# A change to a kernel

A Trainium2 kernel in raw Bass. Each change is traced through the code before it is run; then its result is given, and at the end why.

## The inputs

From the reference program:

~~~python
D_MODEL = 1024
BATCH = 1
SEQ = 512
DEPTH = 2
CHUNK = 64
N_META = 16
D_FF = 2816
N_BRANCH = 3
BRANCH_W = 512
RW_HEADS = 8
RW_HEAD = 64
RW_LORA_W = 64
RW_LORA_A = 64
RW_LORA_G = 128
RW_COLS = 3 * BRANCH_W + RW_LORA_W + RW_LORA_A + RW_LORA_G
RW_GN_EPS = 64e-5
ML_HEADS = 4
ML_HEAD = 128
ML_CONV = 4
ML_CHUNK = 64
ML_COLS = 4 * BRANCH_W + 2 * ML_HEADS
DSA_HEADS = 8
DSA_HEAD = 64
DSA_LATENT = 128
IDX_HEADS = 8
IDX_HEAD = 64
TOPK_MAX = 256
QBLOCK = 128
DSA_COLS = BRANCH_W + DSA_LATENT + IDX_HEADS * IDX_HEAD + IDX_HEAD + IDX_HEADS
GATE_COLS = N_BRANCH * D_MODEL
N_IN = RW_COLS + ML_COLS + DSA_COLS + GATE_COLS
NORM_EPS = 1e-6
kernel_name = "hybrid_rwkv7_mlstm_dsa_macaron_encoder"
_drawn_inputs = setup_inputs
def setup_inputs(seed: int = 0) -> dict:
    key = jax.random.key(seed)
    ks = iter(jax.random.split(key, 32))
    f32 = jnp.float32
    def nrm(shape, scale):
        return jax.random.normal(next(ks), shape, f32) * scale
    return {
        "x": nrm((BATCH, SEQ, D_MODEL), 1.0),
        "meta_tokens": nrm((N_META, D_MODEL), 1.0),
        "norm_gain": 1.0 + nrm((DEPTH, 6, D_MODEL), 0.02),
        "ffn_w_in": nrm((DEPTH, 2, D_MODEL, 2 * D_FF), D_MODEL ** -0.5),
        "ffn_w_out": nrm((DEPTH, 2, D_FF, D_MODEL), D_FF ** -0.5),
        "w_in": nrm((DEPTH, D_MODEL, N_IN), D_MODEL ** -0.5),
        "rw_mu": jax.random.uniform(next(ks), (DEPTH, RW_COLS), f32),
        "rw_w0": jnp.linspace(-6.5, -1.5, BRANCH_W, dtype=f32) + nrm((DEPTH, BRANCH_W), 0.1),
        "rw_w_up": nrm((DEPTH, RW_LORA_W, BRANCH_W), RW_LORA_W ** -0.5),
        "rw_a0": nrm((DEPTH, BRANCH_W), 0.1),
        "rw_a_up": nrm((DEPTH, RW_LORA_A, BRANCH_W), RW_LORA_A ** -0.5),
        "rw_g_up": nrm((DEPTH, RW_LORA_G, BRANCH_W), RW_LORA_G ** -0.5),
        "rw_k_k": 0.85 + nrm((DEPTH, BRANCH_W), 0.02),
        "rw_k_a": 1.0 + nrm((DEPTH, BRANCH_W), 0.02),
        "rw_r_k": nrm((DEPTH, RW_HEADS, RW_HEAD), 0.1),
        "rw_gn_gain": 1.0 + nrm((DEPTH, BRANCH_W), 0.02),
        "rw_gn_bias": nrm((DEPTH, BRANCH_W), 0.02),
        "ml_conv_w": nrm((DEPTH, ML_CONV, 2 * BRANCH_W), ML_CONV ** -0.5),
        "ml_conv_b": nrm((DEPTH, 2 * BRANCH_W), 0.02),
        "ml_i_bias": nrm((DEPTH, ML_HEADS), 0.1),
        "ml_f_bias": jnp.linspace(3.0, 6.0, ML_HEADS, dtype=f32) + nrm((DEPTH, ML_HEADS), 0.1),
        "ml_norm_gain": 1.0 + nrm((DEPTH, BRANCH_W), 0.02),
        "dsa_kv_norm": 1.0 + nrm((DEPTH, DSA_LATENT), 0.02),
        "dsa_w_uk": nrm((DEPTH, DSA_HEADS, DSA_HEAD, DSA_LATENT), DSA_HEAD ** -0.5),
        "dsa_w_uv": nrm((DEPTH, DSA_HEADS, DSA_LATENT, DSA_HEAD), DSA_LATENT ** -0.5),
        "w_branch": nrm((DEPTH, N_BRANCH, BRANCH_W, D_MODEL), BRANCH_W ** -0.5),
        "w_out": nrm((DEPTH, D_MODEL, D_MODEL), D_MODEL ** -0.5),
    }
def setup_inputs(seed=0):
    import zlib
    import numpy as np
    out = dict(_drawn_inputs(seed))
    spreads = {}
    factors = {'rw_k_k': 3.073,
     'rw_gn_gain': 2.938,
     'ml_conv_b': 2.812,
     'ml_i_bias': 64.0,
     'ml_norm_gain': 2.836,
     'dsa_kv_norm': 3.766}
    for name, (base, spread) in spreads.items():
        noise = np.random.default_rng([zlib.crc32(name.encode()), seed]).standard_normal(out[name].shape)
        drawn = base * np.exp(spread * noise) if base else spread * noise
        out[name] = __import__('jax').numpy.asarray(drawn.astype(out[name].dtype))
    for name, factor in factors.items():
        out[name] = (out[name] * factor).astype(out[name].dtype)
    return out
~~~

## The kernel

This version passes the check below. Parts that the changes do not touch are left out, as marked.

~~~python
import math
from contextlib import ExitStack
import numpy as np
import concourse.bass as bass
from concourse import mybir
F32 = mybir.dt.float32
F32R = mybir.dt.float32r
ALU = mybir.AluOpType
ACT = mybir.ActivationFunctionType
AX = mybir.AxisListType.X
ds = bass.ds
P = 128
D_MODEL, SEQ, N_META, DEPTH, D_FF = 1024, 512, 16, 2, 2816
T = SEQ + N_META
H2 = T // 2
KD = D_MODEL // P
KF = D_FF // P
BW = 512
RW_COLS, ML_COLS = 1792, 2056
C_IG = RW_COLS + 2048
C_DSA = RW_COLS + ML_COLS
# ... lines 22 to 24 left out
EPS = 1e-6
# ... lines 26 to 33 left out
G_NORM, G_CONVW, G_CONVB, G_MU, G_W0, G_A0, G_KK, G_KA, G_RK, G_GG, G_GB, G_MLN, G_KVN = (
    0, 48, 80, 88, 102, 106, 110, 114, 118, 122, 126, 130, 134)
G_END = 135
# ... lines 37 to 40 left out
QT = [(0, N_META)] + [(N_META + P * j, P) for j in range(SEQ // P)]
ST_ = [(s, min(P, T - s)) for s in range(0, T, P)]
class Chain:
    def __init__(self, eng, s):
        self.eng, self.s, self.n, self.base = eng, s, 0, 0
# ... lines 46 to 50 left out
        self.start, self.per = self.n, per
# ... lines 52 to 56 left out
def build_program(nc, x, meta_tokens, norm_gain, ffn_w_in, ffn_w_out, w_in, rw_mu, rw_w0, rw_w_up,
# ... lines 58 to 61 left out
    with ctx:
# ... lines 63 to 67 left out
        def S(name):
            if name not in named:
                named[name] = sem(name)
            return named[name]
        def sb(stack, name, shape, dt=F32):
            names[name] = names.get(name, 0) + 1
            return stack.enter_context(nc.sbuf_tensor(f"{name}_{names[name]}", shape, dt))
        PS = ctx.enter_context(nc.psum_tensor("PS", [P, 8, 512], F32))
        h = sb(ctx, "h", [P, KD, T])
        fo = sb(ctx, "fo", [P, KD, T])
        uh = sb(ctx, "u_high", [P, KD, T], F32R)
        ul = sb(ctx, "u_low", [P, KD, T], F32R)
        ident = sb(ctx, "ident", [P, P])
# ... lines 81 to 86 left out
        prm = sb(ctx, "prm", [P, G_END])
        rs = sb(ctx, "rs", [P, T])
        dve_own, act_own, pool_own, pe_own = sem("dve_own"), sem("act_own"), sem("pool_own"), sem("pe_own")
        landed = [sem(f"weights_landed{i}") for i in range(4)]
# ... lines 91 to 97 left out
            return (sb(st, "W", [P, 2, units, P]), sb(st, "W_high", [P, 2, units, P], F32R),
                    sb(st, "W_low", [P, 2, units, P], F32R))
        def exact(dst, wh, wl, xh, xl, first, final):
            nc.tensor.matmul(dst, wh, xh, start=first, stop=False)
            nc.tensor.matmul(dst, wh, xl, start=False, stop=False)
            return nc.tensor.matmul(dst, wl, xh, start=False, stop=final)
# ... lines 104 to 113 left out
        def clear():
            with nc.Block() as block:
                @block.sync
                def _(sp):
                    numbers = [s.num for s in sems]
                    assert numbers == list(range(numbers[0], numbers[0] + len(numbers)))
                    sp.sem_clear(range(numbers[0], numbers[-1] + 1))
# ... lines 121 to 137 left out
        def halves(ap):
            return ap.rearrange("p (a n) -> p a n", a=2)
# ... lines 140 to 143 left out
                def _(sp):
                    sp.dma_start(xt[0:N_META, 0, :], meta_tokens).then_inc(loaded, 16)
                    for j in range(4):
                        sp.dma_start(xt[:, 1 + j, :], x[0, j * P:(j + 1) * P, :]).then_inc(loaded, 16)
# ... lines 148 to 192 left out
                def _(v):
                    for f in range(KD):
                        v.wait_ge(ev["pe_to_dve"], f + 1)
                        b = 2 * (f % 4)
                        nc.vector.tensor_copy(h[:, f, 0:400], PS[:, b, 0:400])
                        nc.vector.tensor_copy(h[:, f, 400:T], PS[:, b + 1, 0:T - 400]).then_inc(ev["dve_to_pe"], 1)
# ... lines 199 to 226 left out
                def _(pe):
                    pe.wait_ge(loaded, 13 * 16)
                    nc.tensor.transpose(PS[:, 0, 0:G_MU], pa[0:G_MU, :], ident[0:G_MU, 0:G_MU])
                    n = G_END - G_MU
                    nc.tensor.transpose(PS[:, 0, G_MU:G_END], pb[0:n, :], ident[0:n, 0:n]
                                        ).then_inc(ev["pe_to_dve"], 1)
                @block.vector
                def _(v):
                    v.wait_ge(ev["pe_to_dve"], 1)
                    nc.vector.tensor_copy(prm[:], PS[:, 0, 0:G_END]).then_inc(dve_own, 1)
# ... lines 237 to 242 left out
                self.diag = sb(st, "diag", [P, len(ST_), P])
# ... lines 244 to 355 left out
                def _(act):
                    norms.scalar(act)
                @block.tensor
                def _(pe):
                    norms.tensor(pe)
                @block.vector
                def _(v):
                    norms.vector(v)
                @block.gpsimd
                def _(g):
                    norms.gpsimd(g)
# ... lines 367 to 377 left out
                        sp.sem_inc(S("split"), 2)
# ... lines 379 to 385 left out
                    def _(g):
                        norms.gpsimd(g)
                        with g.Fori(0, NI) as i:
                            for s in range(4):
                                low_part(g, 4 * i + s, W, WH, WL, s % 2, KD)
# ... lines 391 to 436 left out
        def phase_ffn_out(hh, hl, l, which):
            with ExitStack() as st:
                KH = KF // 2
# ... lines 440 to 442 left out
                with nc.Block() as block:
                    @block.sync
                    def _(sp):
                        sp.sem_inc(S("split"), 2)
# ... lines 447 to 454 left out
                    def _(g):
                        with g.Fori(0, NI) as i:
                            for s in range(4):
                                low_part(g, 4 * i + s, W, WH, WL, s % 2, KH)
                    @block.scalar
                    def _(act):
                        with act.Fori(0, NI) as i:
                            for s in range(4):
                                high_part(act, 4 * i + s, 32 * i + 16 * (s // 2) + 16, W, WH, s % 2, KH)
                    @block.tensor
                    def _(pe):
                        pe.sem_inc(tile_done, 2)
                        pe.sem_inc(dve_evac, 2)
                        with pe.Fori(0, NI) as i:
                            for s in range(4):
# ... lines 470 to 472 left out
                                for k in range(KH):
                                    for a in range(2):
                                        half = slice(a * H2, (a + 1) * H2)
# ... lines 476 to 488 left out
        def phase_proj(pj, tok, w, xh, xl, l, c0, n, small_too, post=None, pre=None):
            with ExitStack() as st:
                W, WH, WL = weight_buffers(st, KD + 1)
                wv = w[ds(l, 1)].rearrange("a (k p) n -> p (a k) n", p=P)
# ... lines 493 to 498 left out
                with nc.Block() as block:
                    @block.sync
                    def _(sp):
                        sp.sem_inc(S("split"), 2)
# ... lines 503 to 540 left out
                    def _(pe):
# ... lines 542 to 545 left out
                        def tile(t, s, weights):
                            pe.wait_ge(S("split"), t + 3)
                            pe.wait_ge(dve_evac, t + 1)
                            for k in range(KD):
                                for a in range(2):
                                    half = slice(a * H2, (a + 1) * H2)
# ... lines 552 to 589 left out
        def phase_merge(y_of, mh, ml, l, st):
            acc = sb(st, "acc", [P, 3, T])
            gt = sb(st, "gt", [P, 3, T])
            W, WH, WL = weight_buffers(st, KD)
            WB = sb(st, "W_branch", [P, 2, 3 * BW // P, P])
            wv = w_in[ds(l, 1)].rearrange("a (k p) n -> p (a k) n", p=P)
            wb = w_branch[ds(l, 1)].rearrange("a g (k p) n -> p (a g k) n", p=P)
            NI = KD // 2
            with nc.Block() as block:
                @block.sync
                def _(sp):
                    sp.sem_inc(S("split"), 2)
# ... lines 602 to 614 left out
                def _(g):
                    with g.Fori(0, NI) as i:
                        for s in range(6):
                            low_part(g, 6 * i + s, W, WH, WL, s % 2, KD)
# ... lines 619 to 632 left out
                def _(pe):
# ... lines 634 to 636 left out
                    with pe.Fori(0, NI) as i:
                        for m in range(2):
                            for s in range(3):
# ... lines 640 to 644 left out
                                for k in range(KD):
                                    for a in range(2):
                                        half = slice(a * H2, (a + 1) * H2)
# ... lines 648 to 686 left out
        def phase_end(st):
            ot = sb(st, "ot", [P, 4, D_MODEL])
# ... lines 689 to 702 left out
                def _(v):
                    for n in range(8):
                        v.wait_ge(ev["pe_to_dve"], n + 1)
                        nc.vector.tensor_copy(ot[:, n // 2, (n % 2) * 512:(n % 2) * 512 + 512], PS[:, n % 4, :]
                                              ).then_inc(ev["dve_to_pe"], 1)
                @block.sync
                def _(sp):
                    for j in range(4):
                        sp.wait_ge(ev["dve_to_pe"], 2 * j + 2)
                        sp.dma_start(out[0, j * P:(j + 1) * P, :], ot[:, j, :]).then_inc(stored, 16)
                    sp.wait_ge(stored, 64)
        def phase_rwkv(pj, tok, y_of, l, st):
# ... lines 715 to 741 left out
                def _(sp):
                    for dst, src in ((lora[0:64], rw_w_up), (lora[64:P], rw_a_up), (gup[:], rw_g_up)):
                        sp.dma_start(dst, src[ds(l, 1)].rearrange("a k n -> (a k) n")).then_inc(loaded, 16)
# ... lines 745 to 797 left out
                def _(g):
                    g.wait_ge(S("decays"), 1)
                    g.wait_ge(S("r_mixed"), 1)
                    g.tensor_tensor(r_, r_, s2[:], ALU.mult).then_inc(S("r_scaled"), 1)
# ... lines 802 to 868 left out
            flat = lambda t: t.rearrange("p a n -> p (a n)")
# ... lines 870 to 1057 left out
            with nc.Block() as block:
# ... lines 1059 to 1095 left out
                def _(act):
                    act.wait_ge(S("centred"), 1)
                    nc.scalar.activation(s3[:], y, ACT.Square).then_inc(S("y_squares"), 1)
                    act.wait_ge(S("var_recip"), 1)
                    nc.scalar.activation(rq[:], rq[:], ACT.Sqrt).then_inc(S("var_rsqrt"), 1)
                @block.tensor
                def _(pe):
# ... lines 1103 to 1113 left out
                        pe.wait_ge(S("var_wide"), m + 1)
                        token_spread(lambda j: wide[:, m, j], m).then_inc(S("var_spread"), 1)
                    pe.wait_ge(S("bonus_terms"), 1)
                    pe.wait_ge(S("scaled_out"), 1)
# ... lines 1118 to 1145 stand in the diff
                    for b in range(2):
                        sp.dma_start(wuk[64 * b:64 * b + 64],
# ... lines 1148 to 1155 stand in the diff
                                                start=True, stop=True)
# ... lines 1157 to 1296 stand in the diff
                    assert TOPK == 16 * H
                    def scores(j):
                        n, nk = QT[j][1], sum(QT[j])
                        for hd in range(H):
                            s, q = (j - 1) * H + hd, hd % 2
                            v.wait_ge(S("relu"), s + 1)
                            if hd == 0:
                                own(nc.vector.tensor_scalar(score[0:n, 0:nk], relu[0:n, q, 0:nk], wi[0:n, j, hd:hd + 1],
                                                            None, ALU.mult))
                            else:
                                own(nc.vector.scalar_tensor_tensor(
                                    out=score[0:n, 0:nk], in0=relu[0:n, q, 0:nk], scalar=wi[0:n, j, hd:hd + 1],
                                    in1=score[0:n, 0:nk], op0=ALU.mult, op1=ALU.add))
                            v.sem_inc(S("scored"), 1)
                        own(nc.vector.memset(score[0:64, nk - 64:nk], FILL))
                    def select(j):
# ... lines 1313 to 1347 stand in the diff
                            nk1 = sum(QT[j + 1])
                            b1 = bias[:, (j + 1) % 2]
# ... lines 1350 to 1358 stand in the diff
            NS = len(ST_)
            cv = sb(st, "cv", [P, 8, T])
            vt = sb(st, "vt", [P, NS, BW])
            gi, gf, bsum, msum, tmp4, one4, zer4 = (sb(st, n, [4, T]) for n in (
# ... lines 1363 to 1371 left out
            flat = lambda b: PS[:, b:b + 2].rearrange("p a n -> p (a n)")
            hy = y_of[1]
            def spans(j0):
                return ((j0, 512), (512, T)) if j0 < 512 else ((512, T),)
            with nc.Block() as block:
                @block.sync
                def _(sp):
                    for c, src in enumerate((ml_i_bias, ml_f_bias)):
                        sp.dma_start(ibf[:, c:c + 1], src[ds(l, 1)].rearrange("a h -> h a")).then_inc(loaded, 16)
# ... lines 1381 to 1440 left out
                def _(act):
# ... lines 1442 to 1447 left out
                    for j, (t0, n) in enumerate(ST_):
                        act.wait_ge(S("v_turned"), j + 1)
                        nc.scalar.activation(vt[0:n, j], PS[0:n, 4 + j % 2, :], ACT.Copy).then_inc(S("v_out"), 1)
# ... lines 1451 to 1457 left out
            with nc.Block() as block:
# ... lines 1459 to 1504 left out
                def _(v):
# ... lines 1506 to 1509 left out
                    v.wait_ge(S("spread_out"), H)
                    def decay(e):
# ... lines 1512 to 1515 left out
                        nc.vector.tensor_scalar(dd[0:n, e % 2, s0:T], nmb[0:n, hd, s0:T], at[0:n, i, hd:hd + 1], 0.0,
                                                ALU.add, ALU.min).then_inc(S("decay_log"), 1)
# ... lines 1518 to 1554 left out
                def _(act):
# ... lines 1556 to 1559 left out
                    def sums_out(hd):
                        act.wait_ge(S("summed"), NS * (hd + 1))
                        nc.scalar.activation(hy[:, hd], flat(4)[:, 0:T], ACT.Copy).then_inc(S("sums_out"), 1)
# ... lines 1563 to 1570 left out
                    act.wait_ge(S("sums_out"), H)
                    nc.scalar.activation(hq[:], hy, ACT.Square).then_inc(S("h_squares"), 1)
# ... lines 1573 to 1587 left out
        with nc.Fori(0, DEPTH) as l:
            run(phase_params, l)
            def ffn(which, post):
                with ExitStack() as st:
                    hh = sb(st, "hidden_high", [P, KF, T], F32R)
                    hl = sb(st, "hidden_low", [P, KF, T], F32R)
                    phase_ffn_in(hh, hl, l, which, post, G_NORM + KD * 4 * which)
                    phase_ffn_out(hh, hl, l, which)
            ffn(0, None)
            with ExitStack() as outer:
# ... lines 1598 to 1615 stand in the diff
                mh = sb(outer, "mixed_high", [P, KD, T], F32R)
                ml = sb(outer, "mixed_low", [P, KD, T], F32R)
                with ExitStack() as st:
                    phase_merge(y_of, mh, ml, l, st)
                clear()
                phase_proj(fo, None, w_out, mh, ml, l, 0, KD, False)
            ffn(1, (G_NORM + 3 * KD, 1.0))
# ... lines 1623 to 1640 left out
~~~

## The check

Each version is built for the chip and then run in the instruction-level simulator with its race detector on. The run must end, and the outputs must be finite and agree with the reference within bounds. A version can fail by a data race, a semaphore race, a deadlock, NaN or inf, wrong values, a read of memory that it has not written, or a refusal by the build. The simulator fills memory that was never written with NaN and refuses most reads of bytes that still belong to an earlier tile. The race detector takes semaphore waits and drains, with what follows from them, as order. Queue order serves between TensorE's matmuls and transposes, except in the row-tile case below; on another engine it does not order a compute instruction's write after an earlier compute instruction's read, whatever the distance. It also counts as data races, when nothing orders them, two engines on one PSUM bank and 32-partition quadrant, reads included; two matmuls from different row tiles of one tiling mode into one bank and quadrant; and two Pool instructions in which different Q7 cores both read or both write the same 16 partitions, the cores being counted from each operand's start partition. A wait on an engine's compute instruction covers its earlier compute instructions. Most reads of SBUF or PSUM bytes last written under another tensor's name are refused, padding included.

## Change 1, to the kernel above

~~~diff
--- before.py
+++ after.py
@@ -1118,28 +1118,89 @@
                     sums(lambda m: s2[:, m], lambda m: half_ones[:], "sum_bonus")
                     pe.wait_ge(S("sum_bonus_out"), 1)
                     sums(lambda m: pj[:, T_G], lambda m: gup[:, m * P:(m + 1) * P], "gates")
-        def phase_dsa(pj, tok, y_of, l, st):
+        class Dense:
+            UK, RING = 4, 3
+            def __init__(self, st, wv, c0, tiles, dst, bank):
+                self.W = sb(st, "dW", [P, self.RING, self.UK, P])
+                self.WH = sb(st, "dW_high", [P, self.RING, self.UK, P], F32R)
+                self.WL = sb(st, "dW_low", [P, self.RING, self.UK, P], F32R)
+                self.wv, self.c0, self.tiles, self.dst, self.bank = wv, c0, tiles, dst, bank
+                self.units = tiles * KD // self.UK
+                self.per = KD // self.UK
+                self.given, self.split, self.emptied = 0, 0, 0
+            def load(self, sp, u):
+                r, k0, c = u % self.RING, u % self.per * self.UK, self.c0 + u // self.per * P
+                if u >= self.RING:
+                    sp.wait_ge(S("d_split"), u - self.RING + 1)
+                sp.dma_start(self.W[:, r], self.wv[:, k0:k0 + self.UK, c:c + P]).then_inc(landed[r], 16)
+            def high(self, act, u):
+                r = u % self.RING
+                act.wait_ge(landed[r], 16 * (u // self.RING) + 16)
+                if u >= self.RING:
+                    act.wait_ge(S("d_unit"), u - self.RING + 1)
+                nc.scalar.activation(self.WH[:, r], self.W[:, r], ACT.Copy).then_inc(S("d_high"), 1)
+            def low(self, g, u):
+                r = u % self.RING
+                g.wait_ge(S("d_high"), u + 1)
+                g.tensor_tensor(self.WL[:, r], self.W[:, r], self.WH[:, r].bitcast(F32), ALU.subtract
+                                ).then_inc(S("d_split"), 1)
+            def blocks(self, pe, n):
+                for i in range(self.given, self.given + n):
+                    u, k, r = i // self.UK, i % KD, i // self.UK % self.RING
+                    if i % self.UK == 0:
+                        pe.wait_ge(S("d_split"), u + 1)
+                    if k == 0 and i:
+                        pe.wait_ge(S("d_out"), i // KD)
+                    for a in range(2):
+                        half = slice(a * H2, (a + 1) * H2)
+                        last = exact(PS[:, self.bank + a, 0:H2], self.WH[:, r, i % self.UK], self.WL[:, r, i % self.UK],
+                                     uh[:, k, half], ul[:, k, half], k == 0, k == KD - 1)
+                    if i % self.UK == self.UK - 1:
+                        last.then_inc(S("d_unit"), 1)
+                self.given += n
+            def after(self, act, given):
+                while KD * (self.emptied + 1) <= given:
+                    t = self.emptied
+                    act.wait_ge(S("d_unit"), self.per * (t + 1))
+                    nc.scalar.activation(halves(self.dst[:, t]), PS[:, self.bank:self.bank + 2, 0:H2], ACT.Copy
+                                         ).then_inc(S("d_out"), 1)
+                    self.emptied += 1
+                while self.split < min(self.units, given // self.UK + self.RING):
+                    self.high(act, self.split)
+                    self.split += 1
+        def phase_dsa(pj, tok, pj_ml, y_of, l, st):
             H = 8
             Q0, CKV, QI, KI = 0, 4, 5, 9
             qlat = sb(st, "qlat", [P, H, T])
             wuk = sb(st, "wuk", [P, 4, P])
             wuv = sb(st, "wuv", [P, H, 64])
-            sq = sb(st, "dsa_sq", [P, T])
             ckv_tok = sb(st, "ckv_tok", [P, 5, P])
             wi = sb(st, "wi", [P, 5, H])
             relu = sb(st, "relu", [P, 2, T])
             score = sb(st, "score", [P, T])
             best = sb(st, "best", [P, 8])
             bias = sb(st, "bias", [P, 2, T])
-            lg = sb(st, "lg", [P, 2, T])
+            lg = sb(st, "lg", [P, 3, T])
             pt = sb(st, "pt", [P, 2, 5, P])
             ot = sb(st, "ot_dsa", [P, H, P])
-            stat = sb(st, "stat", [P, 2, 4])
+            diag = sb(st, "diag_dsa", [P, 2, P])
+            stat = sb(st, "stat", [P, 3, 4])
+            sq = lg[:, 2]
             flat = lambda b: PS[:, b:b + 2].rearrange("p a n -> p (a n)")
             ckv = pj[:, CKV]
             NQ = len(QT)
+            dense = Dense(st, w_in[ds(l, 1)].rearrange("a (k p) n -> p (a k) n", p=P), RW_COLS, 16, pj_ml, 6)
+            START = (8, 4, 4)
+            PER_STEP = ((1, 2), (1, 2), (1, 1), (1, 2), (1, 2), (1, 1), (2, 2), (2, 2))
+            LAST_STEPS = ((1, 1),) * H
+            share = lambda e: LAST_STEPS[e % H] if e // H == NQ - 1 else PER_STEP[e % H]
+            given_after = [sum(START) + sum(sum(share(i)) for i in range(e + 1)) for e in range(NQ * H)]
+            assert given_after[-1] == 16 * KD
             def spans(nk):
                 return ((0, min(nk, 512)),) + (((512, nk),) if nk > 512 else ())
+            def ahead(j, hd):
+                return ("logits", j, hd) if hd < H else ("index", j + 1, hd - H) if j + 2 < NQ else (
+                    "logits", j + 1, hd - H) if j + 1 < NQ else None
             with nc.Block() as block:
                 @block.sync
                 def _(sp):
@@ -1148,8 +1209,70 @@
                                      dsa_w_uk[ds(l, 1)].rearrange("o (a b) d c -> b d (o a) c", b=2)[b]
                                      ).then_inc(loaded, 16)
                     sp.dma_start(wuv[:], dsa_w_uv[ds(l, 1)].rearrange("o h c d -> c (o h) d")).then_inc(loaded, 16)
+                    for u in range(dense.units):
+                        dense.load(sp, u)
+                @block.gpsimd
+                def _(g):
+                    for u in range(dense.units):
+                        dense.low(g, u)
                 @block.tensor
                 def _(pe):
+                    def index(j, hd):
+                        t0, n = QT[j + 1]
+                        s, b, q = j * H + hd, 64 * (hd % 2), hd % 2
+                        if hd >= 2:
+                            pe.wait_ge(S("relu"), s - 1)
+                        elif j:
+                            pe.wait_ge(S("logits_out"), (j - 1) * H + 7 + hd)
+                        for k0, k1 in spans(t0 + n):
+                            last = nc.tensor.matmul(flat(2 * q)[0:n, k0:k1], pj[b:b + 64, QI + hd // 2, t0:t0 + n],
+                                                    pj[b:b + 64, KI, k0:k1], start=True, stop=True)
+                        last.then_inc(S("index"), 1)
+                    def logits(j, hd):
+                        t0, n = QT[j]
+                        e, q = j * H + hd, hd % 2
+                        if hd < 2 and j + 1 < NQ:
+                            pe.wait_ge(S("relu"), j * H + 7 + hd)
+                        elif e >= 2:
+                            pe.wait_ge(S("logits_out"), e - 1)
+                        for k0, k1 in spans(t0 + n):
+                            last = nc.tensor.matmul(flat(2 * q)[0:n, k0:k1], qlat[:, hd, t0:t0 + n],
+                                                    pj[:, CKV, k0:k1], start=True, stop=True)
+                        last.then_inc(S("logits"), 1)
+                    def turn(j, hd):
+                        n = QT[j][1]
+                        e = j * H + hd
+                        pe.wait_ge(S("diagonal"), e + 1)
+                        if e >= 1:
+                            pe.wait_ge(S("probs_turned_out"), e)
+                        if hd == 0 and j:
+                            pe.wait_ge(S("y"), j)
+                        for m in range(j + 1):
+                            k0, kn = QT[m]
+                            dst = PS[0:kn, 5, 0:n] if m == 0 else PS[0:kn, 4, (m - 1) * P:(m - 1) * P + n]
+                            last = nc.tensor.matmul(dst, lg[0:n, e % 3, k0:k0 + kn], diag[0:n, e % 2, 0:n],
+                                                    start=True, stop=True)
+                        last.then_inc(S("probs_turned"), 1)
+                    def values(j, hd):
+                        n = QT[j][1]
+                        e = j * H + hd
+                        pe.wait_ge(S("probs_turned_out"), e + 1)
+                        if e >= 2:
+                            pe.wait_ge(S("value"), e - 1)
+                        c = P + P * (e % 2)
+                        for m in range(j + 1):
+                            k0, kn = QT[m]
+                            last = nc.tensor.matmul(PS[:, 5, c:c + n], ckv_tok[0:kn, m], pt[0:kn, e % 2, m, 0:n],
+                                                    start=m == 0, stop=m == j)
+                        last.then_inc(S("value_made"), 1)
+                    def outputs(j):
+                        n = QT[j][1]
+                        pe.wait_ge(S("value"), (j + 1) * H)
+                        for hd in range(H):
+                            b = 64 * (hd % 2)
+                            last = nc.tensor.matmul(PS[b:b + 64, 4, (hd // 2) * P:(hd // 2) * P + n], wuv[:, hd],
+                                                    ot[:, hd, 0:n], start=True, stop=True)
+                        last.then_inc(S("y_made"), 1)
                     pe.wait_ge(S("ckv_squares"), 1)
                     for a in range(2):
                         last = nc.tensor.matmul(PS[:, a, 0:H2], ones[:], sq[:, a * H2:(a + 1) * H2],
@@ -1157,140 +1280,131 @@
                     last.then_inc(S("ckv_sum"), 1)
                     pe.wait_ge(loaded, 48)
                     for hd in range(H):
-                        b, m = 64 * (hd % 2), hd % 3 + 1
-                        if hd >= 3:
-                            pe.wait_ge(S("qlat"), hd - 2)
+                        b, m = 64 * (hd % 2), hd % 2 + 1
+                        if hd >= 2:
+                            pe.wait_ge(S("qlat"), hd - 1)
                         for a in range(2):
                             last = nc.tensor.matmul(PS[:, 2 * m + a, 0:H2], wuk[b:b + 64, hd // 2],
                                                     pj[b:b + 64, Q0 + hd // 2, a * H2:(a + 1) * H2],
                                                     start=True, stop=True)
                         last.then_inc(S("qlat_made"), 1)
+                    dense.blocks(pe, START[0])
                     pe.wait_ge(S("ckv"), 1)
                     for j, (t0, n) in enumerate(QT):
                         last = nc.tensor.transpose(PS[0:n, j // 4, (j % 4) * P:(j % 4 + 1) * P],
                                                    pj[:, CKV, t0:t0 + n], ident[:])
                     last.then_inc(S("ckv_turned"), 1)
+                    pe.wait_ge(S("qlat"), H)
+                    pe.wait_ge(S("ckv_turned_out"), 1)
+                    index(0, 0)
+                    index(0, 1)
+                    dense.blocks(pe, START[1])
+                    for j, (t0, n) in enumerate(QT):
+                        if j + 1 < NQ:
+                            index(j, 2)
+                            index(j, 3)
+                            if j:
+                                values(j - 1, H - 1)
+                            else:
+                                dense.blocks(pe, START[2])
+                            index(j, 4)
+                            index(j, 5)
+                            if j:
+                                outputs(j - 1)
+                            index(j, 6)
+                            index(j, 7)
+                            logits(j, 0)
+                            logits(j, 1)
+                        else:
+                            values(j - 1, H - 1)
+                            outputs(j - 1)
+                        for hd in range(H):
+                            before, between = share(j * H + hd)
+                            what = ahead(j, hd + 2)
+                            if what:
+                                (logits if what[0] == "logits" else index)(*what[1:])
+                            dense.blocks(pe, before)
+                            turn(j, hd)
+                            dense.blocks(pe, between)
+                            if hd:
+                                values(j, hd - 1)
+                    values(NQ - 1, H - 1)
+                    outputs(NQ - 1)
                 @block.scalar
                 def _(act):
-                    nc.scalar.activation(sq[:], ckv, ACT.Square).then_inc(S("ckv_squares"), 1)
+                    def relus(j, hd):
+                        s, q = j * H + hd, hd % 2
+                        n1, nk1 = QT[j + 1][1], sum(QT[j + 1])
+                        act.wait_ge(S("index"), s + 1)
+                        if s >= 2:
+                            act.wait_ge(S("scored"), s - 1)
+                        nc.scalar.activation(relu[0:n1, q, 0:nk1], flat(2 * q)[0:n1, 0:nk1], ACT.Relu
+                                             ).then_inc(S("relu"), 1)
+                    def exponentials(j, hd):
+                        n, nk = QT[j][1], sum(QT[j])
+                        q = (j * H + hd) % 3
+                        act.wait_ge(S("max"), j * H + hd + 1)
+                        nc.scalar.activation(lg[0:n, q, 0:nk], lg[0:n, q, 0:nk], ACT.Exp,
+                                             bias=stat[0:n, q, 1:2], accum_out=stat[0:n, q, 2:3]
+                                             ).then_inc(S("exp"), 1)
+                    def turned_out(j, hd):
+                        n = QT[j][1]
+                        e = j * H + hd
+                        q = e % 2
+                        act.wait_ge(S("probs_turned"), e + 1)
+                        if e >= 2:
+                            act.wait_ge(S("value_made"), e - 1)
+                        if j:
+                            nc.scalar.activation(pt[:, q, 1:j + 1, 0:n], PS[:, 4, 0:j * P].rearrange(
+                                "p (m n) -> p m n", n=P)[:, :, 0:n], ACT.Copy)
+                        nc.scalar.activation(pt[0:N_META, q, 0, 0:n], PS[0:N_META, 5, 0:n], ACT.Copy
+                                             ).then_inc(S("probs_turned_out"), 1)
+                    def value_out(j, hd):
+                        n = QT[j][1]
+                        e = j * H + hd
+                        act.wait_ge(S("value_made"), e + 1)
+                        if j and hd == 0:
+                            act.wait_ge(S("y_made"), j)
+                        c = P + P * (e % 2)
+                        nc.scalar.activation(ot[:, hd, 0:n], PS[:, 5, c:c + n], ACT.Copy).then_inc(S("value"), 1)
+                    nc.scalar.activation(sq, ckv, ACT.Square).then_inc(S("ckv_squares"), 1)
                     act.wait_ge(S("ckv_recip"), 1)
                     nc.scalar.activation(rs[:], rs[:], ACT.Sqrt).then_inc(S("ckv_rsqrt"), 1)
                     for hd in range(H):
                         act.wait_ge(S("qlat_made"), hd + 1)
-                        m = hd % 3 + 1
+                        m = hd % 2 + 1
                         nc.scalar.activation(halves(qlat[:, hd]), PS[:, 2 * m:2 * m + 2, 0:H2], ACT.Copy,
                                              scale=0.125).then_inc(S("qlat"), 1)
-                @block.vector
-                def _(v):
-                    own = Chain(v, dve_own)
-                    v.wait_ge(S("ckv_sum"), 1)
-                    own(nc.vector.tensor_scalar(halves(rs[:]), PS[:, 0:2, 0:H2], 1.0 / P, EPS, ALU.mult, ALU.add))
-                    nc.vector.reciprocal(rs[:], rs[:]).then_inc(S("ckv_recip"), 1)
-                    v.wait_ge(S("ckv_rsqrt"), 1)
-                    nc.vector.scalar_tensor_tensor(out=ckv, in0=ckv, scalar=prm[:, G_KVN:G_KVN + 1], in1=rs[:],
-                                                   op0=ALU.mult, op1=ALU.mult).then_inc(S("ckv"), 1)
+                        if hd == 3:
+                            dense.after(act, 0)
+                    dense.after(act, START[0])
                     for j, (t0, n) in enumerate(QT):
-                        nc.vector.tensor_scalar(wi[0:n, j], tok[0:n, j, 0:H], 512.0 ** -0.5, None, ALU.mult)
-                    v.wait_ge(S("ckv_turned"), 1)
-                    for j, (t0, n) in enumerate(QT):
-                        nc.vector.tensor_copy(ckv_tok[0:n, j], PS[0:n, j // 4, (j % 4) * P:(j % 4 + 1) * P])
-            clear()
-            with nc.Block() as block:
-                @block.tensor
-                def _(pe):
-                    def index(j):
-                        t0, n = QT[j]
+                        if j + 1 < NQ:
+                            if j == 0:
+                                relus(0, 0)
+                                relus(0, 1)
+                                dense.after(act, START[0] + START[1])
+                            relus(j, 2)
+                            relus(j, 3)
+                            if j:
+                                value_out(j - 1, H - 1)
+                            else:
+                                dense.after(act, sum(START))
+                            for hd in range(4, H):
+                                relus(j, hd)
+                        else:
+                            value_out(j - 1, H - 1)
+                        exponentials(j, 0)
                         for hd in range(H):
-                            s, b, q = (j - 1) * H + hd, 64 * (hd % 2), hd % 2
-                            if s >= 2:
-                                pe.wait_ge(S("relu"), s - 1)
-                            if hd < 2 and j > 1:
-                                pe.wait_ge(S("logits_out"), (j - 1) * H)
-                            for k0, k1 in spans(t0 + n):
-                                last = nc.tensor.matmul(flat(2 * q)[0:n, k0:k1], pj[b:b + 64, QI + hd // 2, t0:t0 + n],
-                                                        pj[b:b + 64, KI, k0:k1], start=True, stop=True)
-                            last.then_inc(S("index"), 1)
-                    for j, (t0, n) in enumerate(QT):
-                        nk = t0 + n
-                        if j + 1 < NQ:
-                            index(j + 1)
-                        def logits(hd):
-                            e, q = j * H + hd, hd % 2
-                            if j + 1 < NQ and hd < 2:
-                                pe.wait_ge(S("relu"), (j + 1) * H)
-                            if e >= 2:
-                                pe.wait_ge(S("logits_out"), e - 1)
-                            for k0, k1 in spans(nk):
-                                last = nc.tensor.matmul(flat(2 * q)[0:n, k0:k1], qlat[:, hd, t0:t0 + n],
-                                                        pj[:, CKV, k0:k1], start=True, stop=True)
-                            last.then_inc(S("logits"), 1)
-                        def values(hd):
-                            e, q = j * H + hd, hd % 2
-                            pe.wait_ge(S("probs"), e + 1)
-                            if e >= 1:
-                                pe.wait_ge(S("probs_turned_out"), e)
-                            for m in range(j + 1):
-                                k0, kn = QT[m]
-                                dst = PS[0:kn, 5, 0:n] if m == 0 else PS[0:kn, 4, (m - 1) * P:(m - 1) * P + n]
-                                last = nc.tensor.transpose(dst, lg[0:n, q, k0:k0 + kn], ident[0:n, 0:n])
-                            last.then_inc(S("probs_turned"), 1)
-                            pe.wait_ge(S("probs_turned_out"), e + 1)
-                            if e >= 1:
-                                pe.wait_ge(S("value"), e)
-                            for m in range(j + 1):
-                                k0, kn = QT[m]
-                                last = nc.tensor.matmul(PS[:, 6, 0:n], ckv_tok[0:kn, m], pt[0:kn, q, m, 0:n],
-                                                        start=m == 0, stop=m == j)
-                            last.then_inc(S("value_made"), 1)
-                        logits(0)
-                        logits(1)
-                        for hd in range(H):
-                            if hd + 2 < H:
-                                logits(hd + 2)
-                            values(hd)
-                        pe.wait_ge(S("value"), (j + 1) * H)
-                        if j:
-                            pe.wait_ge(S("y"), j)
-                        for hd in range(H):
-                            b = 64 * (hd % 2)
-                            last = nc.tensor.matmul(PS[b:b + 64, 7, (hd // 2) * P:(hd // 2) * P + n], wuv[:, hd],
-                                                    ot[:, hd, 0:n], start=True, stop=True)
-                        last.then_inc(S("y_made"), 1)
-                @block.scalar
-                def _(act):
-                    for j, (t0, n) in enumerate(QT):
-                        nk = t0 + n
-                        for hd in range(H if j + 1 < NQ else 0):
-                            s, q = j * H + hd, hd % 2
-                            n1, nk1 = QT[j + 1][1], QT[j + 1][0] + QT[j + 1][1]
-                            act.wait_ge(S("index"), s + 1)
-                            if s >= 2:
-                                act.wait_ge(S("scored"), s - 1)
-                            nc.scalar.activation(relu[0:n1, q, 0:nk1], flat(2 * q)[0:n1, 0:nk1], ACT.Relu
-                                                 ).then_inc(S("relu"), 1)
-                        def exponentials(hd):
-                            q = hd % 2
-                            act.wait_ge(S("max"), j * H + hd + 1)
-                            nc.scalar.activation(lg[0:n, q, 0:nk], lg[0:n, q, 0:nk], ACT.Exp,
-                                                 bias=stat[0:n, q, 1:2], accum_out=stat[0:n, q, 2:3]
-                                                 ).then_inc(S("exp"), 1)
-                        exponentials(0)
-                        for hd in range(H):
-                            e, q = j * H + hd, hd % 2
                             if hd + 1 < H:
-                                exponentials(hd + 1)
-                            act.wait_ge(S("probs_turned"), e + 1)
-                            if e >= 2:
-                                act.wait_ge(S("value_made"), e - 1)
-                            if j:
-                                nc.scalar.activation(pt[:, q, 1:j + 1, 0:n], PS[:, 4, 0:j * P].rearrange(
-                                    "p (m n) -> p m n", n=P)[:, :, 0:n], ACT.Copy)
-                            nc.scalar.activation(pt[0:N_META, q, 0, 0:n], PS[0:N_META, 5, 0:n], ACT.Copy
-                                                 ).then_inc(S("probs_turned_out"), 1)
-                            act.wait_ge(S("value_made"), e + 1)
-                            if j and hd == 0:
-                                act.wait_ge(S("y_made"), j)
-                            nc.scalar.activation(ot[:, hd, 0:n], PS[:, 6, 0:n], ACT.Copy).then_inc(S("value"), 1)
+                                exponentials(j, hd + 1)
+                            turned_out(j, hd)
+                            dense.after(act, given_after[j * H + hd])
+                            if hd:
+                                value_out(j, hd - 1)
+                            if hd >= 6 and j + 2 < NQ:
+                                relus(j + 1, hd - 6)
+                    value_out(NQ - 1, H - 1)
                 @block.vector
                 def _(v):
                     own = Chain(v, dve_own)
@@ -1313,35 +1427,58 @@
                         n, nk = QT[j][1], sum(QT[j])
                         own(nc.vector.max(best[0:n], score[0:n, 0:nk]))
                         own(nc.vector.match_replace(score[0:n, 0:nk], best[0:n], score[0:n, 0:nk], TAKEN))
+                    def outputs_out(j):
+                        t0, n = QT[j]
+                        v.wait_ge(S("y_made"), j + 1)
+                        nc.vector.tensor_copy(y_of[2][:, :, t0:t0 + n], PS[:, 4].rearrange(
+                            "p (a n) -> p a n", n=P)[:, :, 0:n]).then_inc(S("y"), 1)
+                    v.wait_ge(S("ckv_sum"), 1)
+                    own(nc.vector.tensor_scalar(halves(rs[:]), PS[:, 0:2, 0:H2], 1.0 / P, EPS, ALU.mult, ALU.add))
+                    nc.vector.reciprocal(rs[:], rs[:]).then_inc(S("ckv_recip"), 1)
+                    v.wait_ge(S("ckv_rsqrt"), 1)
+                    nc.vector.scalar_tensor_tensor(out=ckv, in0=ckv, scalar=prm[:, G_KVN:G_KVN + 1], in1=rs[:],
+                                                   op0=ALU.mult, op1=ALU.mult).then_inc(S("ckv"), 1)
+                    for j, (t0, n) in enumerate(QT):
+                        own(nc.vector.tensor_scalar(wi[0:n, j], tok[0:n, j, 0:H], 512.0 ** -0.5, None, ALU.mult))
                     own(nc.vector.memset(bias[:, 0, 0:N_META], 0.0))
+                    v.wait_ge(S("ckv_turned"), 1)
+                    for j, (t0, n) in enumerate(QT):
+                        own(nc.vector.tensor_copy(ckv_tok[0:n, j], PS[0:n, j // 4, (j % 4) * P:(j % 4 + 1) * P]))
+                    v.sem_inc(S("ckv_turned_out"), 1)
                     for j, (t0, n) in enumerate(QT):
                         nk = t0 + n
                         more = j + 1 < NQ
                         if more:
                             scores(j + 1)
+                        if j:
+                            outputs_out(j - 1)
                         def maxima(hd):
-                            e, q = j * H + hd, hd % 2
+                            e = j * H + hd
+                            q = e % 3
                             v.wait_ge(S("logits"), e + 1)
-                            if e >= 2:
-                                v.wait_ge(S("probs_turned"), e - 1)
+                            if e >= 3:
+                                v.wait_ge(S("probs_turned"), e - 2)
                             own(nc.vector.tensor_tensor_reduce(
-                                out=lg[0:n, q, 0:nk], in0=flat(2 * q)[0:n, 0:nk], in1=bias[0:n, j % 2, 0:nk],
+                                out=lg[0:n, q, 0:nk], in0=flat(2 * (hd % 2))[0:n, 0:nk], in1=bias[0:n, j % 2, 0:nk],
                                 scale=1.0, scalar=TAKEN, op0=ALU.add, op1=ALU.max, accum_out=stat[0:n, q, 0:1]))
                             v.sem_inc(S("logits_out"), 1)
                             own(nc.vector.tensor_scalar(stat[0:n, q, 1:2], stat[0:n, q, 0:1], -1.0, None, ALU.mult))
                             v.sem_inc(S("max"), 1)
                         maxima(0)
+                        maxima(1)
                         for hd in range(H):
-                            e, q = j * H + hd, hd % 2
-                            if hd + 1 < H:
-                                maxima(hd + 1)
+                            e = j * H + hd
+                            q = e % 3
                             if more:
                                 select(j + 1)
                             v.wait_ge(S("exp"), e + 1)
                             own(nc.vector.reciprocal(stat[0:n, q, 3:4], stat[0:n, q, 2:3]))
-                            own(nc.vector.tensor_scalar(lg[0:n, q, 0:nk], lg[0:n, q, 0:nk], stat[0:n, q, 3:4], None,
-                                                        ALU.mult))
-                            v.sem_inc(S("probs"), 1)
+                            if e >= 2:
+                                v.wait_ge(S("probs_turned"), e - 1)
+                            nc.vector.tensor_scalar(diag[0:n, e % 2, 0:n], ident[0:n, 0:n], stat[0:n, q, 3:4], None,
+                                                    ALU.mult).then_inc(S("diagonal"), 1)
+                            if hd + 2 < H:
+                                maxima(hd + 2)
                             if more:
                                 select(j + 1)
                         if more:
@@ -1350,9 +1487,7 @@
                             own(nc.vector.tensor_scalar(b1[:, 0:nk1], score[:, 0:nk1], TAKEN, NEG,
                                                         ALU.not_equal, ALU.mult))
                             own(nc.vector.memset(b1[0:64, nk1 - 64:nk1], NEG))
-                        v.wait_ge(S("y_made"), j + 1)
-                        nc.vector.tensor_copy(y_of[2][:, :, t0:t0 + n], PS[:, 7].rearrange(
-                            "p (a n) -> p a n", n=P)[:, :, 0:n]).then_inc(S("y"), 1)
+                    outputs_out(NQ - 1)
         def phase_mlstm(pj, tok, y_of, l, st):
             H = 4
             MQ, MK, MV, MO = 0, 4, 8, 12
@@ -1598,18 +1733,22 @@
                 y_dsa = sb(outer, "y_dsa", [P, 4, T])
                 y_of = (fo[:, 0:4], fo[:, 4:8], y_dsa[:])
                 with ExitStack() as st:
-                    pj = sb(st, "pj", [P, 16, T])
+                    pj = sb(st, "pj_rw", [P, 14, T])
+                    phase_proj(pj, None, w_in, uh, ul, l, 0, 14, False, (G_NORM + KD, 0.5), G_NORM + 2 * KD)
+                    phase_rwkv(pj, None, y_of, l, st)
+                    clear()
+                with ExitStack() as st:
                     tok = sb(st, "tok", [P, 5, 16])
-                    for name, branch, c0, n, small_too in (
-                            ("rw", phase_rwkv, 0, 14, False), ("dsa", phase_dsa, C_DSA, 9, True),
-                            ("ml", phase_mlstm, RW_COLS, 16, False)):
-                        if name == "rw":
-                            phase_proj(pj, tok, w_in, uh, ul, l, c0, n, small_too, (G_NORM + KD, 0.5), G_NORM + 2 * KD)
-                        else:
-                            phase_proj(pj, tok, w_in, uh, ul, l, c0, n, small_too)
-                        with ExitStack() as st2:
-                            branch(pj, tok, y_of, l, st2)
+                    pj_ml = sb(st, "pj_ml", [P, 16, T])
+                    with ExitStack() as st2:
+                        pj = sb(st2, "pj_dsa", [P, 10, T])
+                        phase_proj(pj, tok, w_in, uh, ul, l, C_DSA, 9, True)
+                        with ExitStack() as st3:
+                            phase_dsa(pj, tok, pj_ml, y_of, l, st3)
                         clear()
+                    with ExitStack() as st2:
+                        phase_mlstm(pj_ml, tok, y_of, l, st2)
+                    clear()
                 if debug is not None:
                     debug(nc, "fo", fo, l)
                     debug(nc, "y_dsa", y_dsa, l)
~~~

### Trace

1. Hunks in order.
- Class `Dense`: rings dW, dW_high, dW_low of 3 slots × 4 units, PSUM banks 6 and 7, semaphores `landed[0..2]`, d_high, d_split, d_unit, d_out, output to `pj_ml`.
- `phase_dsa` setup: `lg` and `stat` go to 3 slots, `sq = lg[:, 2]`, new `diag_dsa` with 2 slots, and a schedule `START`/`PER_STEP`/`LAST_STEPS`.
- Sync and Pool: dense loads and low parts.
- TensorE: index and logits in banks 0-3, `turn` in banks 4 and 5, `values` moved from bank 6 to bank 5 columns 128-383, `outputs` moved from bank 7 to bank 4. The `clear()` between the two blocks goes.
- ScalarE: `turned_out`, `value_out` and the relus are reordered, with `dense.after`.
- VectorE: the probabilities are no longer scaled. A diagonal of reciprocals is built, and maxima run two ahead.
- Driver: `pj_rw`, `pj_ml` and `pj_dsa` replace the shared `pj`; mLSTM reads `pj_ml`.

2. Schedule count. `START` sums to 16. `PER_STEP` sums to 3+3+2+3+3+2+4+4 = 24, and four query tiles give 96. The last tile gives 8 × 2 = 16. The total is 128 = 16 × 8, so the assert holds and all 16 tiles of `pj_ml` are written before mLSTM.

3. Dense ring. Unit 3 reuses slot 0. The load waits d_split >= 1, which covers both Pool's read of W and, through d_high, ScalarE's read. `high(3)` waits d_unit >= 1, so PE has read WH[0]; it also waits `landed[0]` >= 32, whose load followed Pool's read of slot 0. `low(3)` follows d_high >= 4, so WL[0] is free too. `landed` must start at 0; the end of `phase_proj` is among the left-out lines.

4. Dense banks 6 and 7. Block i=8 has k == 0 and waits d_out >= 1. ScalarE's copy waits d_unit >= 2, the end of tile 0. Each pass over the two banks alternates under these waits.

5. Can dense deadlock against ScalarE? `blocks` may need d_out from `after(e)`, which follows `turned_out(e)`. A tile finished in `before` of step e has its copy after `turn(e)`, which PE issues before `between`. For e=0, i=16 is in `before` and waits d_out >= 2; `dense.after(act, sum(START))` supplies it. For e=3, i=24 waits d_out >= 3, supplied by `after(24)` at e=2. No cycle appears there.

6. Prologue banks. The sums use 0-1 and qlat uses 2-5 with `m = hd % 2 + 1`; head 2 waits qlat >= 1. The transposes go to 0-1 after ckv >= 1, which follows VectorE's read of them. `index(0,0)` waits ckv_turned_out >= 1 and `index(0,1)` in banks 2-3 follows qlat >= 8. `sq` in lg slot 2 is first overwritten at e=2, long after ckv_sum.

7. Banks 0-3 in the main loop. With `j + 1 < NQ`, `logits(j,0)` waits relu >= 8j+7, the relu of head 6, the last reader of banks 0-1. `index(j,0)` with j=1 waits logits_out >= 7, head 6 of tile 0. `index(j,1)` waits >= 8. Both parities close, and the 64-row and 128-row matmuls are separated by these waits.

8. lg, stat and diag rings. Maxima of e=3 waits probs_turned >= 1, so `turn(0)` has read slot 0. The diagonal of e=2 waits probs_turned >= 1, so diag slot 0 is free. `turn` computes lg.T @ diag, which scales column n by 1/sum[n], the old result. Shapes [n, kn] and [n, n] agree.

9. Bank 4. `outputs(j-1)` waits value >= 8j; ScalarE's last `value_out` follows every `turned_out` of that tile, so its bank 4 reads are over. The first `turn` of tile j waits `S("y")` >= j. That closes the moved output.

10. Bank 5 now holds both `PS[0:kn, 5, 0:n]` from `turn` and `PS[:, 5, c:c + n]` from `values`. ScalarE reads both. Is every ScalarE read ordered with the other kind of PE write? Take j=0. PE at hd=1 issues `logits(0,3)`, one block (i=19), `turn(0,1)`, blocks i=20 and 21, then `values(0,0)`.
- `turn(0,1)` raises probs_turned to 2.
- ScalarE's `turned_out(0,1)` waits for that 2 and reads `PS[0:N_META, 5, 0:n]`, partitions 0-15, bank 5.
- `values(0,0)` waits probs_turned_out >= 1, which is `turned_out(0,0)`. Its `value` wait needs e >= 2 and is absent.
So the wait covers the preceding read, not this one.

11. Could the dense blocks in between supply the order? i=20 waits d_split >= 6, unit 5. ScalarE split units up to 6 at `dense.after(act, sum(START))`, since 16//4+3 = 7, before `turned_out(0,1)`. i=20 has k=4, so there is no d_out wait. No VectorE chain leads to it either: nothing waited on by PE here follows that ScalarE read. `values(0,0)` writes partitions 0-127 of bank 5 while the read of partitions 0-15 may run. The columns are disjoint (0-15 against 128-143), but bank 5, quadrant 0 is shared. The Trainium skill's page "PSUM — Partial Sum Buffer" says a TensorE write and a ScalarE read on one bank and quadrant collide even at disjoint columns, and must be guarded by bank × quadrant.

12. The opposite pairing. `value_out(0,0)` reads bank 5 after value_made >= 1. `turn(0,2)` waits diagonal >= 3 and probs_turned_out >= 2. Exp 3 is issued on ScalarE before `turned_out(0,1)`, and `value_out(0,0)` comes after that copy. Neither wait covers it, so this is a second unordered pair. In steady state `values` waits only value >= e-1, also too old to cover the newest read. The removed code had `values` in bank 6 with probs_turned_out >= e+1 for the same head, so neither pairing arose.

13. Space in `phase_dsa`. h, fo, uh, ul 67584; y_dsa 8448; pj_ml 33792; pj_dsa 21120; tok 320; qlat 16896; wuk and wuv 4096; ckv_tok 2560; wi 160; relu 4224; score 2112; best 32; bias 4224; lg 6336; pt 5120; ot 4096; diag 1024; stat 48; dense 18432; rs, prm, ident 3164. The total is 203788 bytes against about 212992. The left-out constants would need to exceed 9 KB to break it.

14. Weighing. The dense stream, the rings and bank 4 close on printed lines. Bank 5 does not: the reads of `turned_out(0,1)` and `value_out(0,0)` have no order with `values(0,0)` and `turn(0,2)`. This holds by missing order from the first query tile of the first layer, whatever the timing. The forecast is a data race by PSUM bank conflict between TensorE and ScalarE on bank 5.

Verdict before the run: it fails with a data race (chance of passing: 6 in 100).

### Result

The version failed with a data race.

~~~text
PsumBankConflict: PSUM bank conflict (core 0): Activation READ(PS) and the earlier PE WRITE(PS) both use PSUM bank 5, partitions 0-31, and nothing orders them: the earlier instruction is PE instruction #6995 and engine Activation is only synchronized with PE instructions through #6982.
Prior Instruction I-6390 :  PE Matmult wait:S[probs_turned_out]>=1 out=[dt.float32@PS_set+2688:[[4096, 128], [1, 16]]] in=[dt.float32@pt_1_set:[[1280, 16], [1, 16]], dt.float32@ckv_tok_1_set:[[640, 16], [1, 128]]] start_tensor_calc=True stop_tensor_calc=True tile_size=(32, 128) tile_position=(0, 0)  update:S[value_made]++1
Current Instruction I-7715 : ACT Activation wait:S[probs_turned]>=2 out=[dt.float32@pt_1_set+640:[[1280, 16], [1, 16]]] in=[dt.float32@PS_set+2560:[[4096, 16], [1, 16]], 0, 1, 0] func=ActivationFunctionType.Copy  update:S[probs_turned_out]++1
~~~

## Trying a fix

Steps 10 to 12 found it: PE #6995 is `values(0, 0)` at 2688 = 5 × 512 + 128, and the Activation is `turned_out(0, 1)` at 2560, synchronized only through #6982. Both directions, and `values` against the preceding `value_out`, need waits; the merged bank stays.

~~~diff
--- before.py
+++ after.py
@@ -1244,4 +1244,6 @@
                         e = j * H + hd
                         pe.wait_ge(S("diagonal"), e + 1)
+                        if e >= 2:
+                            pe.wait_ge(S("value"), e - 1)
                         if e >= 1:
                             pe.wait_ge(S("probs_turned_out"), e)
@@ -1257,7 +1259,7 @@
                         n = QT[j][1]
                         e = j * H + hd
-                        pe.wait_ge(S("probs_turned_out"), e + 1)
-                        if e >= 2:
-                            pe.wait_ge(S("value"), e - 1)
+                        pe.wait_ge(S("probs_turned_out"), e + (2 if hd + 1 < H else 1))
+                        if e >= 1:
+                            pe.wait_ge(S("value"), e)
                         c = P + P * (e % 2)
                         for m in range(j + 1):
~~~

Each `values` now follows every issued `turned_out` and `value_out`, and each `turn` follows the copies of all values issued before it, so bank 5 alternates. The new risk is deadlock: ScalarE reaches `turned_out(e + 1)` without needing `values(e)`, and head 7 waits only for its own turn, so no cycle appears. Space is unchanged. A fault hidden behind this one, in the dense stream or left-out lines, is the main remaining doubt. Chance of passing: 83 in 100.

The patched version passed the check.

The pass confirms that the waits order bank 5 in both directions and bring no deadlock; the patched version was not run on a chip. The patch cures the fault and keeps the merged bank. It gives up overlap of `values` with the next head's `turned_out`. Below head 7 the `value` wait in `values` adds no order, and the one in `turn` adds none for heads 0 and 1. Neither hunk was tested alone. At head 7 `values` also waits for `value_out` of head 6, so its own turn is not its only wait there; ScalarE issues that copy without needing head 7's `values`, so no cycle follows.

## Why change 1 failed

The deciding rule stands in the check and in the Trainium skill's page "PSUM — Partial Sum Buffer": order is needed per bank and quadrant.

Before the change, in the second block of `phase_dsa`, bank 5 held only the turned probabilities, guarded by `probs_turned_out`, and bank 6 held only the values, guarded by `value` >= e. Sharing bank 5 needed waits across the two streams.

On a chip an overlap would raise `PSUM_COLLISION` and can give wrong reads. Whether this timing overlaps is not run.

The trace in hindsight. The forecast before the run was right. Steps 10 and 11 decided it, naming the reported pair and showing that no dense wait orders it. The schedule total of 128 and the space sum of 203788 bytes recount correctly. Step 12's second pair, `value_out(0,0)` against `turn(0,2)`, is real in the code but not named by the message; the patched version orders it by the `value` wait in `turn`. Its remark on `value >= e-1` is also sound: `values(0,1)` had no `value` wait at all. Step 3 rested on left-out lines for the start value of `landed`, and step 13 for the remaining constants. The failing version was built and reached the simulator, so the space already fitted. The patched version leaves both untouched and passed, which bears them out for this check.

To carry over. When a PSUM reallocation puts two product streams into one bank, check each engine's read of either stream against the other stream's next write, by bank and quadrant. A wait for the previous item's copy does not cover the copy now in flight, even at disjoint columns.
